# A change to a kernel

A Trainium2 kernel in Tile. Each change is traced through the code before it is run; then its result is given, and at the end why.

## The inputs

From the reference program:

~~~python
D_MODEL = 2048
BATCH = 1
SEQ = 512
DEPTH = 2
GRID_W = 64
CTX_LEN = 256
D_MIX = D_MODEL
NORM_EPS = 1e-6
D_A = D_MIX // 4
A_HEADS = 4
A_HEAD_DIM = D_A // A_HEADS
A_CHUNK = 128
D_B = D_MIX // 4
B_HEADS = 4
B_KEY_DIM = D_B // B_HEADS
B_VAL_DIM = D_B // B_HEADS
B_CHUNK = 64
D_C = D_MIX // 2
C_HEADS = 4
C_HEAD_DIM = D_C // C_HEADS // 2
C_VAL_DIM = 2 * C_HEAD_DIM
Q_BLOCK = 128
ROPE_THETA = 10000.0
ROPE_AXIS_DIM = C_HEAD_DIM // 2
D_IN = 3 * D_A + 5 * D_B + 4 * D_C
kernel_name = 'hybrid_gmlp_hgrn2_diffattn_dit_trunk'
_drawn_inputs = setup_inputs
def setup_inputs(seed: int = 0) -> dict:
    key = jax.random.key(seed)
    ks = jax.random.split(key, 20)
    f32 = jnp.float32
    def nrm(k, shape, s):
        return jax.random.normal(k, shape, f32) * s
    return {
        'x': nrm(ks[0], (BATCH, SEQ, D_MODEL), 1.0),
        'c': nrm(ks[1], (BATCH, D_MODEL), 1.0),
        'ctx': nrm(ks[2], (BATCH, CTX_LEN, D_MODEL), 1.0),
        'c_ctx': nrm(ks[3], (D_MODEL,), 1.0),
        'ada_w': nrm(ks[4], (DEPTH, D_MODEL, 3 * D_MODEL), 0.5 * D_MODEL ** -0.5),
        'ada_b': nrm(ks[5], (DEPTH, 3 * D_MODEL), 0.02),
        'norm_w': 1.0 + nrm(ks[6], (DEPTH, D_MODEL), 0.02),
        'w_in': nrm(ks[7], (DEPTH, D_MODEL, D_IN), D_MODEL ** -0.5),
        'gmlp_ln_w': 1.0 + nrm(ks[8], (DEPTH, D_A), 0.02),
        'gmlp_ln_b': nrm(ks[9], (DEPTH, D_A), 0.02),
        'gmlp_ws': nrm(ks[10], (DEPTH, A_HEADS, A_CHUNK, A_CHUNK), A_CHUNK ** -0.5),
        'gmlp_bs': 1.0 + nrm(ks[11], (DEPTH, A_HEADS, A_CHUNK), 0.02),
        'hgrn_lower_bounds': nrm(ks[12], (2, DEPTH, D_B), 0.1),
        'hgrn_norm_w': 1.0 + nrm(ks[13], (DEPTH, B_VAL_DIM), 0.02),
        'diff_lambda': nrm(ks[14], (DEPTH, 4, C_HEAD_DIM), 0.1),
        'diff_subln_w': 1.0 + nrm(ks[15], (DEPTH, C_VAL_DIM), 0.02),
        'w_out': nrm(ks[16], (DEPTH, D_MIX, D_MODEL), D_MIX ** -0.5),
        'final_norm_w': 1.0 + nrm(ks[17], (D_MODEL,), 0.02),
    }
def setup_inputs(seed=0):
    import zlib
    import numpy as np
    out = dict(_drawn_inputs(seed))
    spreads = {}
    factors = {'norm_w': 8.0,
     'gmlp_ln_w': 8.0,
     'gmlp_ln_b': 8.0,
     'gmlp_bs': 8.0,
     'hgrn_lower_bounds': 64.0,
     'hgrn_norm_w': 64.0,
     'diff_subln_w': 64.0,
     'final_norm_w': 8.27}
    for name, (base, spread) in spreads.items():
        noise = np.random.default_rng([zlib.crc32(name.encode()), seed]).standard_normal(out[name].shape)
        drawn = base * np.exp(spread * noise) if base else spread * noise
        out[name] = jnp.asarray(drawn.astype(out[name].dtype))
    for name, factor in factors.items():
        out[name] = (out[name] * factor).astype(out[name].dtype)
    return out
~~~

## The kernel

This version passes the check below. Parts that the changes do not touch are left out, as marked.

~~~python
import math
from contextlib import ExitStack
import numpy as np
import concourse.bass as bass
import concourse.tile as tile
from concourse import mybir
from concourse.masks import make_identity
from concourse._compat import with_exitstack
F32 = mybir.dt.float32
F32R = mybir.dt.float32r
U8 = mybir.dt.uint8
BF16 = mybir.dt.bfloat16
AF = mybir.ActivationFunctionType
ALU = mybir.AluOpType
AX = mybir.AxisListType
PSUM = bass.MemoryType.PSUM
DRAM = bass.MemoryType.DRAM
P = 128
D = 2048
KT = D // P
LAT = 512
CTX = 256
T = LAT + CTX
NCH = T // P
NLAT = LAT // P
DEPTH = 2
EPS = 1e-6
SCALE = 128 ** -0.5
LEVELS = 7
MASKS = 5
FWD = (4, 5, 0, 1, 2, 3)
BWD = (5, 4, 3, 2, 1, 0)
COL = dict(au=0, av=4, az=8, bq=12, bi=16, bff=20, bfb=24, bz=28, cq=32, ck=40, cv=48, cz=56)
TOK = (16, 48, 52, 4)
PACK = dict(sel=2, ada_b=96, norm_w=32, hnorm=2, ln_w=8, ln_b=8, subln=4, dlam=8, lbs=16, fnorm=16, masks=MASKS * 32)
def view(t, offset, dims):
    return bass.AP(t.tensor, t.offset + offset, [list(t.ap[0])] + [list(d) for d in dims])
# ... lines 38 to 42 left out
):
    nc = tc.nc
    V, S, G = nc.vector, nc.scalar, nc.gpsimd
    cp = ctx.enter_context(tc.tile_pool(name="cp", bufs=1))
    ap = ctx.enter_context(tc.tile_pool(name="ap", bufs=1))
    wp = ctx.enter_context(tc.tile_pool(name="wp", bufs=1))
    gp = ctx.enter_context(tc.tile_pool(name="gp", bufs=1))
    sp = ctx.enter_context(tc.tile_pool(name="sp", bufs=3))
    ps = ctx.enter_context(tc.tile_pool(name="ps", bufs=1, space=PSUM))
    dp = ctx.enter_context(tc.tile_pool(name="dp", bufs=1, space=DRAM))
    uid = [0]
    pinned = [True]
    pinned_pe = [False]
    class PE:
        @staticmethod
        def kept(i):
            if pinned_pe[0]:
                tc.keep_in_program_order(i)
            return i
        @staticmethod
        def matmul(*args, **kw):
            return PE.kept(nc.tensor.matmul(*args, **kw))
        @staticmethod
        def transpose(*args, **kw):
            return PE.kept(nc.tensor.transpose(*args, **kw))
    def load(dst, src):
        i = nc.sync.dma_start(dst, src)
        if pinned[0]:
            tc.keep_in_program_order(i)
    def nm(s):
        uid[0] += 1
        return f"{s}_{uid[0]}"
    BUFS = dict(A6=2, B6=2, C6=2, K3=4, Q3=4, T3=4, WT=2)
    def g6(tag, dt=F32, shape=(P, 2, T)):
        return gp.tile(list(shape), dt, tag=tag, bufs=BUFS[tag], name=nm(tag))
    def g3(tag, dt=F32, shape=(P, T)):
        return gp.tile(list(shape), dt, tag=tag, bufs=BUFS[tag], name=nm(tag))
    def small(tag, shape, dt=F32, bufs=3):
        return sp.tile(list(shape), dt, tag=tag, bufs=bufs, name=nm(tag))
    def p_main(shape=(P, T)):
        return ps.tile(list(shape), F32, tag="pp", bufs=2, name=nm("pp"))
    def p_one(shape):
        return ps.tile(list(shape), F32, tag="a1", bufs=4, name=nm("a1"))
    def chunk_banks(n):
        return [(c, min(c + 4, n), p_one([P, 4, P])) for c in range(0, n, 4)]
    def const(name, shape, dt=F32):
        return cp.tile(list(shape), dt, tag=name, name=name)
    def load_const(name, src, shape, dt=F32):
        t = const(name, shape, dt)
        load(t, src)
        return t
# ... lines 94 to 101 left out
    cc_s = load_const("cc_s", cc, [P, KT, 2])
    sg_c = g3("T3", shape=(P, KT, 2))
    S.activation(sg_c, cc_s, AF.Sigmoid)
    V.tensor_tensor(cc_s, cc_s, sg_c, op=ALU.mult)
    sc = gp.tile([P, KT, 32], F32, tag="acc", bufs=1, name="sc")
    G.memset(sc, 0.0)
    V.tensor_copy(sc[:, :, 0:2], cc_s)
    def broadcast6(t2d, n):
        return view(t2d, 0, [[0, n], [1, P]])
    xslots = []
    def xslot_reset():
        xslots.clear()
    def xslot(i):
        if 8 <= i < 12:
            return g3("Q3")
        if i % 2 == 0:
            xslots.append(g6("A6" if i < 4 else "B6" if i < 8 else "C6"))
        return xslots[-1][:, i % 2, :]
    def square_into(acc, src, a, b, first, eng):
        if first:
            S.activation(acc[:, a:b], src[:, a:b], AF.Square)
            return
        sq = g3("T3")
        S.activation(sq[:, a:b], src[:, a:b], AF.Square)
        eng.tensor_tensor(acc[:, a:b], acc[:, a:b], sq[:, a:b], op=ALU.add)
    def rstd_broadcast(acc, rb, lo, hi):
        nt, n32 = (hi - lo) // P, (hi - lo) // 32
        pm = p_one([P, 8])
        if hi - lo > 2 * P:
            tr, dg = g3("T3"), g3("T3")
        else:
            both = gp.tile([P, 4 * P], F32, tag="acc", bufs=1, name=nm("acc"))
            tr, dg = both[:, : 2 * P], both[:, 2 * P :]
        V.transpose(tr[:, : hi - lo], acc[:, lo:hi])
        red = small("red", [P, T // 32], bufs=2)
# ... lines 137 to 168 left out
    parts, at = {}, 0
# ... lines 170 to 172 left out
    def per_layer(key):
        n = PACK[key] // DEPTH
        return [parts[key][:, l * n : (l + 1) * n] for l in range(DEPTH)]
# ... lines 176 to 193 left out
    def ada_src(l, nb, kt, n):
        return ada_w[l, nb, :, kt : kt + n, :]
    slots = [0]
    def ada_slot(n0):
        tags = ["K3"] * 4
        if n0 < 12:
            tags = tags + [f"{w}{i}" for i in range(12, 16) for w in ("hi", "lo")]
        else:
            tags = tags + ["A6", "A6", "B6", "B6"]
        slots[0] += 1
        tag = tags[slots[0] % len(tags)]
        if tag in BUFS:
            return g3(tag, shape=(P, 3, 256))
        return ap.tile([P, 3, 256], F32, tag=tag, bufs=1, name=nm("adaw"))
    def ada_pe(l, n0):
        pa = p_one([P, 260])
        kt = 0
        while kt < KT:
# ... lines 212 to 224 left out
            kt += nk
        sb = g3("T3", shape=(P, 256))
        V.tensor_copy(sb, pa[:, :256])
        pt = pa[:, 256:260].rearrange("p (n i) -> p n i", i=2)
# ... lines 229 to 231 left out
    def ada_dve(l, nb):
        acc = gp.tile([P, 2, 256], F32, tag="acc", bufs=1, name=nm("acc"))
        for kt in range(KT):
            if kt % 2 == 0:
                wt = wp.tile([P, 2, 256], F32, tag="adas", bufs=2, name=nm("adas"))
# ... lines 237 to 245 left out
            yield
        tr = g3("T3", shape=(P, 16, 32))
        V.transpose(tr.rearrange("p a b -> p (a b)"), acc.rearrange("p a b -> p (a b)"))
        red = small("red", [P, T // 32], bufs=2)
        V.tensor_reduce(red[:, :16], tr, axis=AX.X, op=ALU.add)
        return red
    def ada_close(l, nb, red):
        pt = p_one([P, 2, 2])
        for q in range(4):
            PE.matmul(
                pt[32 * q : 32 * q + 32, :, :],
                fold,
                view(red, q, [[4, 2], [8, 2]]),
                start=True,
                stop=True,
                tile_position=(0, 32 * q),
            )
        ada_finish(l, 2 * nb, 2, pt)
    def act_tiles(i):
        hi = ap.tile([P, T], F32R, tag=f"hi{i}", bufs=1, name=nm(f"hi{i}"))
        lo = ap.tile([P, T], F32R, tag=f"lo{i}", bufs=1, name=nm(f"lo{i}"))
        return hi, lo
    def h_tile(l, kt, x, rb, tiles=None, parts=((0, 0, LAT), (1, LAT, T))):
        hi, lo = tiles or act_tiles(kt)
        t = g3("T3")
        for i, a, b in parts:
            shift = adaT[l][:, kt, i : i + 1]
# ... lines 273 to 280 left out
    def split_into(hi, lo, src):
        S.copy(hi, src)
        V.tensor_tensor(lo, src, hi.bitcast(F32), op=ALU.subtract)
    def w_split(raw, spare=None):
        if spare == "adas":
            wh, wl = (wp.tile([P, 4, P], F32R, tag="adas", bufs=2, name=nm("ws")) for _ in range(2))
        elif spare:
            wh, wl = (g3(t, F32R, (P, 4, P)) for t in spare)
        else:
            wh = wp.tile([P, 4, P], F32R, tag="wh", bufs=5, name=nm("wh"))
            wl = wp.tile([P, 4, P], F32R, tag="wl", bufs=5, name=nm("wl"))
        split_into(wh, wl, raw)
        return wh, wl
    def weights(src):
        return [w_quarter(src, g) for g in range(4)]
    def w_quarter(src, g, spare=None):
        raw = wp.tile([P, 4, P], F32, tag="raw", bufs=5, name=nm("raw"))
        load(raw, src[:, 4 * g : 4 * g + 4, :])
        return w_split(raw, spare)
    def tok_weights(src):
        out = []
        for kt in range(KT):
            raw = wp.tile([P, 4, P], F32, tag="raw", bufs=5, name=nm("raw"))
            load(raw.rearrange("p c n -> p (c n)"), src[kt])
            out.append(w_split(raw))
        return out
    class TokGroup:
        def __init__(self, nch):
            self.nch = nch
            self.banks = [p_one([P, 512]) for _ in range(nch - 4)]
            for _ in range(2):
                pair = ps.tile([P, 2, 512], F32, tag="pp", bufs=2, name=nm("pp"))
                self.banks += [pair[:, 0, :], pair[:, 1, :]]
        def mm(self, ws, acts, split=0):
# ... lines 315 to 319 left out
            for step in steps:
                for kt, c in step:
# ... lines 322 to 324 left out
                    for i, (x, w) in enumerate(((hi, wh), (hi, wl), (lo, wh))):
                        PE.matmul(
                            self.banks[c],
                            x[:, cs],
                            w,
                            start=(kt == 0 and i == 0),
                            stop=(kt == KT - 1 and i == 2),
                            skip_group_check=True,
                        )
                yield
        def store(self, scr, func):
            for c, bank in enumerate(self.banks):
                t = g3("T3")
                if func == AF.Copy:
                    S.copy(t[:, :512], bank)
                else:
                    S.activation(t[:, :512], bank, func)
                S.dma_start(scr[:, c, :], t[:, :512])
    def mm_group(pt, wq, acts, g, ks=range(4), only=None):
        wh, wl = wq
        for dst, s in only or pt.ranges():
            shared = pt.host is not None and s.start == LAT
            for k in ks:
                kt = 4 * g + k
                hi, lo = acts[kt]
                for i, (w, a) in enumerate(((wh, hi), (wh, lo), (wl, hi))):
                    PE.matmul(
                        dst,
                        w[:, k, :],
                        a[:, s],
                        start=(kt == 0 and i == 0 and not shared),
                        stop=(kt == KT - 1 and i == 2),
                        skip_group_check=True,
                    )
    yscr = [[dp.tile([P, T], F32, tag=f"y{l}_{j}", name=f"y{l}_{j}") for j in range(12)] for l in range(DEPTH)]
    tscr = [[dp.tile([P, NCH, 512], F32, tag=f"t{l}_{g}", name=f"t{l}_{g}") for g in range(4)] for l in range(DEPTH)]
    xscr = [dp.tile([P, T], F32, tag=f"x1_{j}", name=f"x1_{j}") for j in range(KT)]
    rope_c = rope_s = mask_s = None
    sub_s, nlam, lb_s, oml_s = {}, {}, {}, {}
    def prepare():
        nonlocal mask_s
        mask_s = const("mask", [P, MASKS * 32], U8)
        V.tensor_copy(mask_s, parts["masks"])
    def prepare_rest():
        nonlocal rope_c, rope_s
        rope_c = load_const("rope_c", rope[0], [P, LAT])
        rope_s = load_const("rope_s", rope[1], [P, LAT])
        for l in range(DEPTH):
            lam_init = 0.8 - 0.6 * math.exp(-0.3 * l)
            s0 = const(f"sub{l}", [P, 2])
            V.tensor_scalar(s0, subw_s[l], 1.0 - lam_init, None, op0=ALU.mult)
            sub_s[l] = s0
            dl = dl_s[l]
            pr = small("lpr", [P, 2], bufs=1)
            V.tensor_tensor(pr, view(dl, 0, [[2, 2]]), view(dl, 1, [[2, 2]]), op=ALU.mult)
            pl = p_one([P, 2])
            PE.matmul(pl, ones, pr, start=True, stop=True)
            ex = small("lex", [P, 2], bufs=1)
            S.activation(ex, pl, AF.Exp)
            nl = const(f"nlam{l}", [P, 1])
            V.scalar_tensor_tensor(nl, ex[:, 1:2], -lam_init, ex[:, 0:1], op0=ALU.add, op1=ALU.subtract)
            nlam[l] = nl
        mx = small("lbm", [P, 2, 4], bufs=1)
        V.tensor_tensor(mx, lbt[:, :, 0, :], lbt[:, :, 1, :], op=ALU.max)
        e = g3("T3", shape=(P, 2, DEPTH, 4))
        for j in range(DEPTH):
            V.tensor_tensor(e[:, :, j, :], lbt[:, :, j, :], mx, op=ALU.subtract)
        S.activation(e, e, AF.Exp)
        sm = small("lbsum", [P, 2, 4], bufs=1)
        V.tensor_tensor(sm, e[:, :, 0, :], e[:, :, 1, :], op=ALU.add)
        rc = small("lbr", [P, 2, 4], bufs=1)
        V.reciprocal(rc, sm)
        for j in range(DEPTH):
            V.tensor_tensor(e[:, :, j, :], e[:, :, j, :], rc, op=ALU.mult)
        lb = const("lb1", [P, 2, 4])
        V.tensor_tensor(lb, e[:, :, 0, :], e[:, :, 1, :], op=ALU.add)
        V.tensor_tensor(lb, lb, e[:, :, 0, :], op=ALU.subtract)
        om = const("oml1", [P, 2, 4])
        V.tensor_scalar(om, lb, -1.0, 1.0, op0=ALU.mult, op1=ALU.add)
        lb_s[1], oml_s[1] = lb, om
    class Proj:
        def __init__(self, width, host=None):
            self.host = host
            if host is not None:
                self.parts = [(p_one([P, LAT]), 0, LAT)]
                if width > LAT:
                    self.parts.append((host.ap[:, T:], LAT, width))
            else:
                t = p_main((P, 2 * LAT))
                self.ap = t
                self.parts = [(t, 0, width)]
        def seg(self, n):
            for t, a, b in self.parts:
                if a < n:
                    e = min(b, n)
                    yield t[:, : e - a], slice(a, e)
        def ranges(self):
            for t, a, b in self.parts:
                for c in range(a, b, 512):
                    e = min(c + 512, b)
                    yield t[:, c - a : e - a], slice(c, e)
        def act(self, dst, func, n, scale=1.0):
            for src, s in self.seg(n):
                if func == AF.Copy:
                    S.copy(dst[:, s], src)
                else:
                    S.activation(dst[:, s], src, func, scale=scale)
        def mul(self, dst, other, n, w=None):
            for src, s in self.seg(n):
                if w is None:
                    V.tensor_tensor(dst[:, s], src, other[:, s], op=ALU.mult)
                else:
                    V.scalar_tensor_tensor(dst[:, s], src, w, other[:, s], op0=ALU.mult, op1=ALU.mult)
    class Layer:
        def __init__(self, l):
            self.l = l
            self.n = T if l < DEPTH - 1 else LAT
            self.nch = self.n // P
    def transpose_all(src, n):
        banks = chunk_banks(n)
        for a, b, pt in banks:
            for c in range(a, b):
                PE.transpose(pt[:, c - a, :], src[:, c * P : (c + 1) * P], ident)
        return banks
    class Hgrn:
        def __init__(self, L, hd):
            self.L, self.hd = L, hd
        def jobs(self):
            h = self.hd
            return [
                (COL["bff"] + h, True, lambda p: self.gate(p, 0)),
                (COL["bfb"] + h, True, lambda p: self.gate(p, 1)),
                (COL["bq"] + h, False, self.query),
                (COL["bz"] + h, False, self.last),
            ]
        def gate(self, p, d):
            l = self.L.l
            if d == 0:
                self.F2 = g6("B6")
                self.K2 = g6("A6")
            f = self.F2[:, 1 - d, :]
            k = self.K2[:, d, :]
            p.act(f, AF.Sigmoid, T)
            p.act(k, AF.Sigmoid, T, scale=-1.0)
            if l > 0:
                om = oml_s[l][:, d, self.hd : self.hd + 1]
                lb = lb_s[l][:, d, self.hd : self.hd + 1]
                V.tensor_scalar(f, f, om, lb, op0=ALU.mult, op1=ALU.add)
                G.tensor_scalar(k, k, om, None, op0=ALU.mult)
        def query(self, p):
            self.silu_query(p)
            for _ in self.levels():
                pass
        def silu_query(self, p):
            sg = g3("T3")
            p.act(sg, AF.Sigmoid, self.L.n)
            self.q = g3("T3")
            p.mul(self.q, sg, self.L.n)
        def levels(self):
            L, q = self.L, self.q
            n, nch = L.n, L.nch
            F2, K2 = self.F2, self.K2
            self.Q2 = Q2 = g6("C6")
            V.tensor_tensor(Q2[:, :, :n], F2[:, :, :n], view(q, 0, [[0, 2], [1, n]]), op=ALU.mult)
            ks = g3("T3")
            G.tensor_tensor(ks[:, :n], K2[:, 0, :n], K2[:, 1, :n], op=ALU.add)
            self.SC = SC = g3("K3", shape=(P, NCH, P))
            compact = SC[:, :nch, 0:32]
            yield
            pt = p_one([P, NCH, 32])
            for c in range(nch):
                for j in range(4):
                    cs = slice(c * P + 32 * j, c * P + 32 * j + 32)
                    PE.matmul(
                        pt[32 * j : 32 * j + 32, c, :],
                        ks[:, cs],
                        q[:, cs],
                        start=True,
                        stop=True,
                        tile_position=(0, 32 * j),
                    )
            V.tensor_tensor(compact, pt[:, :nch, :], view(fold, 0, [[0, nch], [1, 32]]), op=ALU.mult)
            Tb = g6("K3", shape=(P, 2, T // 2))
            tot, stride = F2, T
            other, ostride = Tb, T // 2
            for lv in range(LEVELS):
                m = 1 << lv
                km = g3("T3")
                S.copy(
                    km[:, :n].rearrange("p (j h i) -> p j h i", h=2, i=m),
                    view(K2, 0, [[2 * m, n // (2 * m)], [T + m, 2], [1, m]]),
                )
                yield
                w = max(m, 32)
                pt = p_one([P, NCH, w])
                for c in range(nch):
                    for j in range(P // w):
                        if m < 32:
                            rhs = view(Q2, c * P + 32 * j, [[2 * m, 16 // m], [T + m, 2], [1, m]])
                        else:
                            rhs = view(Q2, (1 - j % 2) * T + c * P + w * (j ^ 1), [[1, w]])
                        PE.matmul(
                            pt[w * j : w * j + w, c, :],
                            km[:, c * P + w * j : c * P + w * j + w],
                            rhs,
                            start=True,
                            stop=True,
                            tile_position=(0, w * j),
                        )
                if m < 32:
                    V.copy_predicated(compact, view(mask_s, lv * 32, [[0, nch], [1, 32]]), pt[:, :nch, :])
                else:
                    for j in range(P // w):
                        S.copy(SC[w * j : w * j + w, :nch, w * (j ^ 1) : w * (j ^ 1) + w], pt[w * j : w * j + w, :nch, :])
                if m == 16:
                    for j in range(1, 4):
                        S.copy(SC[32 * j : 32 * j + 32, :nch, 32 * j : 32 * j + 32], SC[32 * j : 32 * j + 32, :nch, 0:32])
                J, Jq = T // (2 * m), n // (2 * m)
                qv = view(Q2, 0, [[T + m, 2], [2 * m, Jq], [1, m]])
                V.tensor_tensor(qv, qv, view(tot, 1, [[stride - 1, 2], [2, Jq], [0, m]]), op=ALU.mult)
                kf = view(K2, 0, [[2 * m, J], [1, m]])
                G.tensor_tensor(kf, kf, view(tot, stride + 1, [[2, J], [0, m]]), op=ALU.mult)
                kb = view(K2, T + m, [[2 * m, J], [1, m]])
                G.tensor_tensor(kb, kb, view(tot, 0, [[2, J], [0, m]]), op=ALU.mult)
                G.tensor_tensor(
                    view(other, 0, [[ostride, 2], [1, J]]),
                    view(tot, 0, [[stride, 2], [2, J]]),
                    view(tot, 1, [[stride, 2], [2, J]]),
                    op=ALU.mult,
                )
                tot, other = other, tot
                stride, ostride = ostride, stride
            self.tot, self.tstride = tot, stride
            self.Kt = []
            for d in range(2):
                yield
                kt = g3("Q3", shape=(P, NCH, P))
                for a, b, pt in transpose_all(K2[:, d, :], NCH):
                    S.copy(kt[:, a:b, :], pt[:, : b - a, :])
                self.Kt.append(kt)
        def last(self, p):
            self.out_gate(p)
            return self.value
        def value(self):
            self.vt = g3("K3", shape=(P, NCH, P))
            load(self.vt, tscr[self.L.l][0][:, :, self.hd * P : (self.hd + 1) * P])
            self.mix()
            return self.finish
        def mix(self):
            L, vt = self.L, self.vt
            states = []
            for d, order in ((0, FWD), (1, BWD)):
                banks = chunk_banks(NCH)
                pk = lambda c: banks[c // 4][2][:, c % 4, :]
                for c in order[:-1]:
                    PE.matmul(pk(c), self.Kt[d][:, c, :], vt[:, c, :], start=True, stop=True)
                st = g3("Q3", shape=(P, NCH, P))
                for i in range(NCH - 1):
                    c, nx = order[i], order[i + 1]
                    if i == 0:
                        V.tensor_copy(st[:, nx, :], pk(c))
                    else:
                        tt = view(self.tot, (1 - d) * self.tstride + c, [[1, 1]])
                        V.scalar_tensor_tensor(
                            st[:, nx, :], st[:, c, :], tt, pk(c), op0=ALU.mult, op1=ALU.add
                        )
                states.append(st)
            self.o = o = g3("WT", shape=(P, NCH, P))
            ms = small("hms", [P, 8])
            for c in range(L.nch):
                po = p_one([P, P])
                cs = slice(c * P, (c + 1) * P)
                ops = [(self.SC[:, c, :], vt[:, c, :])]
                if c != FWD[0]:
                    ops.append((self.Q2[:, 1, cs], states[0][:, c, :]))
                if c != BWD[0]:
                    ops.append((self.Q2[:, 0, cs], states[1][:, c, :]))
                for i, (a, b) in enumerate(ops):
                    PE.matmul(po, a, b, start=(i == 0), stop=(i == len(ops) - 1))
                V.tensor_copy(o[:, c, :], po)
                junk = small("junk", [P, 256], BF16, bufs=1)
                S.activation(junk[:, :P], po, AF.Square, accum_out=ms[:, c : c + 1])
            nch = L.nch
            V.tensor_scalar(ms[:, :nch], ms[:, :nch], 1.0 / P, EPS, op0=ALU.mult, op1=ALU.add)
            rs = small("hrs", [P, 8])
            G.tensor_tensor(rs[:, :nch], ms[:, :nch], mhalf[:, :nch], op=ALU.pow)
            V.tensor_tensor(o[:, :nch, :], o[:, :nch, :], view(rs, 0, [[1, nch], [0, P]]), op=ALU.mult)
        def out_gate(self, p):
            L = self.L
            n, nch = L.n, L.nch
            sg = g3("T3")
            p.act(sg, AF.Sigmoid, n)
            self.y = g3("WT")
            p.mul(self.y, sg, n, hn_s[L.l][:, 0:1])
        def finish(self):
            L, y = self.L, self.y
            n, nch = L.n, L.nch
            y3 = y.rearrange("p (a b) -> p a b", b=P)
            for a, b, pt in transpose_all(self.o.rearrange("p a b -> p (a b)"), nch):
                V.tensor_tensor(y3[:, a:b, :], y3[:, a:b, :], pt[:, : b - a, :], op=ALU.mult)
            load(yscr[L.l][self.hd][:, :n], y[:, :n])
    class Attn:
        def __init__(self, L, hd):
            self.L, self.hd = L, hd
            self.k, self.q = [None, None], [None, None]
        def jobs(self):
            h = 2 * self.hd
            out = []
            for key, ctxn, fn in (("cz", False, self.out_gate), ("ck", True, self.key), ("cq", False, self.query)):
                for m in range(2):
                    out.append((COL[key] + h + m, ctxn, lambda p, m=m, fn=fn: fn(p, m)))
            return out
        def rotate(self, pt, n, tag):
            p = pt.ap
            sw = g3("T3")
            for a, b in ((0, 32), (32, 0), (64, 96), (96, 64)):
                S.copy(sw[a : a + 32, :LAT], p[b : b + 32, :LAT])
            r = g3("T3")
            V.tensor_tensor(r[:, :LAT], p[:, :LAT], rope_c, op=ALU.mult)
            if n > LAT:
                S.copy(r[:, LAT:n], p[:, LAT:n])
            V.tensor_tensor(sw[:, :LAT], sw[:, :LAT], rope_s, op=ALU.mult)
            V.tensor_tensor(r[:, :LAT], r[:, :LAT], sw[:, :LAT], op=ALU.add)
            hi, lo = g3(tag, F32R), g3(tag, F32R)
            split_into(hi[:, :n], lo[:, :n], r[:, :n])
            return hi, lo
        def key(self, p, m):
            self.k[m] = self.rotate(p, T, "K3")
        def value(self):
            self.vh = g6("A6", F32R, (P, NCH, 2 * P))
            self.vl = g6("A6", F32R, (P, NCH, 2 * P))
            raw = self.vl.bitcast(F32)
            at = (self.hd % 2) * 2 * P
            load(raw, tscr[self.L.l][1 + self.hd // 2][:, :, at : at + 2 * P])
            for a, b in ((0, 3), (3, NCH)):
                split_into(self.vh[:, a:b, :], self.vl[:, a:b, :], raw[:, a:b, :])
        def out_gate(self, p, m):
            n = self.L.n
            if m == 0:
                self.g = g6("B6")
            sg = g3("T3")
            p.act(sg, AF.Sigmoid, n)
            p.mul(self.g[:, m, :], sg, n, sub_s[self.L.l][:, m : m + 1])
        def query(self, p, m):
            self.q[m] = self.rotate(p, self.L.n, "Q3")
            if m == 0:
                self.value()
            if m == 1:
                nq = self.L.nch
                st = [self.scores(0)]
                for qt in range(nq):
                    if qt + 1 < nq:
                        st.append(self.scores(qt + 1))
                    self.mix(qt, *st[qt])
                for mm in range(2):
                    load(yscr[self.L.l][4 + 2 * self.hd + mm][:, : self.L.n], self.g[:, mm, : self.L.n])
        def scores(self, qt):
            l = self.L.l
            k0 = 0 if qt < NLAT else LAT
            nk = T - k0
            c0 = k0 // P
# ... lines 686 to 750 left out
    class Gmlp:
        def __init__(self, L):
            self.L = L
            self.s = [None] * 4
            self.u = [None] * 4
            self.y = [None] * 4
        def jobs(self):
            u, z = (
                [(COL[key] + h, False, lambda p, h=h, fn=fn: fn(p, h)) for h in range(4)]
                for key, fn in (("au", self.up), ("az", self.out_gate))
            )
            return u + z
        def value(self):
            L = self.L
            nch = L.nch
            self.vt = [g6("A6", shape=(P, 3, 512)) for _ in range((nch + 2) // 3)]
            self.cst = g6("C6", shape=(P, 3, 512))
            load(self.cst[:, 0, :], ws[L.l])
            load(self.cst[:, 1, :], bs[L.l].to_broadcast([P, 512]))
            for i, vt in enumerate(self.vt):
                e = min(3, nch - 3 * i)
                load(vt[:, :e, :], tscr[L.l][3][:, 3 * i : 3 * i + e, :])
        def mix(self):
            L = self.L
            l, n, nch = L.l, L.n, L.nch
            mv = small("mv", [P, NCH, 2], bufs=1)
            for c in range(nch):
                st = small("bst", [P, 6])
                V.bn_stats(st, self.vt[c // 3][:, c % 3, :])
                V.bn_aggr(mv[:, c, :], st)
            ve = small("ve", [P, 8], bufs=1)
            V.tensor_scalar(ve[:, :nch], mv[:, :nch, 1], EPS, None, op0=ALU.add)
            rs = small("lrs", [P, 8], bufs=1)
            G.tensor_tensor(rs[:, :nch], ve[:, :nch], mhalf[:, :nch], op=ALU.pow)
            for c in range(nch):
                v = self.vt[c // 3][:, c % 3, :]
                V.tensor_scalar(v, v, mv[:, c, 0:1], rs[:, c : c + 1], op0=ALU.subtract, op1=ALU.mult)
            prs = p_one([P, 512])
            PE.matmul(prs, ones, self.cst[:, 0, :], start=True, stop=True)
            for h in range(4):
                hs = slice(h * P, (h + 1) * P)
                b = self.cst[:, 1, hs]
                V.scalar_tensor_tensor(b, prs[:, hs], lnb_s[l][:, h : h + 1], b, op0=ALU.mult, op1=ALU.add)
            for h in range(4):
                hs = slice(h * P, (h + 1) * P)
                s = g3("Q3", shape=(P, NCH, P))
                for a, b, pt in chunk_banks(nch):
                    for c in range(a, b):
                        PE.matmul(
                            pt[:, c - a, :], self.vt[c // 3][:, c % 3, hs], self.cst[:, 0, hs], start=True, stop=True
                        )
                    V.scalar_tensor_tensor(
                        s[:, a:b, :],
                        pt[:, : b - a, :],
                        lnw_s[l][:, h : h + 1],
                        broadcast6(self.cst[:, 1, hs], b - a),
                        op0=ALU.mult,
                        op1=ALU.add,
                    )
                self.s[h] = s.rearrange("p a b -> p (a b)")
                G.tensor_tensor(self.s[h][:, :n], self.s[h][:, :n], self.u[h][:, :n], op=ALU.mult)
        def up(self, p, h):
            n = self.L.n
            if h == 0:
                pair = g6("B6")
                self.u[:2] = [pair[:, 0, :], pair[:, 1, :]]
            elif h > 1:
                self.u[h] = g3("K3")
            p.act(self.u[h], AF.Gelu, n)
            if h == 0:
                self.value()
            if h == 3:
                self.mix()
        def out_gate(self, p, h):
            n = self.L.n
            sg = g3("T3")
            p.act(sg, AF.Sigmoid, n)
            p.mul(sg, sg, n)
            y = self.s[h]
            V.tensor_tensor(y[:, :n], y[:, :n], sg[:, :n], op=ALU.mult)
            self.y[h] = y
    LEAD = 4
    AHEAD = 2
    AT = (4, 6)
    HEAD = 2
    CH = (1, 2)
    GM = (2, 3)
    TAILM = 2
    LASTW = (None, ("K3", "K3"), ("K3", "K3"), "adas")
    EARLY = 3
    TOKLAST = 4
    TOKFILL = (2, 2, 2, 3)
    LEVEL = 4
    SPLIT = 4
    LATE = 10
    TAILK = 2
    PREP = 16
    FILL = dict(Hgrn=8, Attn=7, Gmlp=4, Out=7)
    def advance(fill, n):
        for _ in range(n):
            if next(fill, 0) == 0:
                break
    def run_layer(l, xs, rb, pre, fillers, chain=None, ahead=()):
        L = Layer(l)
        units = [Hgrn(L, h) for h in range(4)] + [Attn(L, h) for h in range(4)]
        units[0].sibling, units[2].sibling = units[1], units[3]
        gm = Gmlp(L)
        units.append(gm)
        owner = [u for u in units for j in u.jobs()]
        jobs = [j for u in units for j in u.jobs()]
        width = lambda j: T if (j[1] or L.n == T) else LAT
        acts = []
        lead = jobs[:LEAD]
        fetch = lambda j: weights(w_in[l, j[0]])
        pts = []
        for i, j in enumerate(lead):
            pts.append(Proj(width(j), host=pts[i - 2] if i >= 2 else None))
        for g in range(4):
            qs = [w_quarter(w_in[l, j[0]], g) for j in lead]
            if chain is not None and g == 0:
                for part in ((0, 0, LAT), (1, LAT, T)):
                    for k in range(4):
                        if part[0] == 0:
                            acts.append(ahead[k] if k < len(ahead) else h_tile(l, k, xs[k], rb, parts=[part]))
                        else:
                            h_tile(l, k, xs[k], rb, acts[k], [part])
                        for i in (2, 3, 0, 1):
                            rng = [(d, c) for d, c in pts[i].ranges() if c.start == part[1]]
                            if rng:
                                mm_group(pts[i], qs[i], acts, g, [k], rng)
                        if part[0] == 0 and k in CH:
                            next(chain, None)
                continue
            for k in range(4):
                kt = 4 * g + k
                pre(kt + AHEAD)
                acts.append(h_tile(l, kt, xs[kt], rb))
                if kt < KT - TAILK:
                    for i in (0, 1, 2, 3) if l == 0 else (2, 3, 0, 1):
                        mm_group(pts[i], qs[i], acts, g, range(k, k + 1))
        for i in (0,2,1,3):
            mm_group(pts[i], qs[i], acts, 3, range(4 - TAILK, 4))
        n = L.n
        def out_act(pos):
            hi, lo = act_tiles(pos)
            if pos < 12:
                raw = g3("T3")
                load(raw[:, :n], yscr[l][pos][:, :n])
            else:
                raw = gm.y[pos - 12]
            split_into(hi[:, :n], lo[:, :n], raw[:, :n])
            return hi, lo
        rest = jobs[LEAD:]
        nxt = tok_weights(w_tok[l, 0])
        u0 = units[0]
        u0.gate(pts[0], 0)
        u0.silu_query(pts[2])
        u0.gate(pts[1], 1)
        u0.out_gate(pts[3])
        lv = u0.levels()
        next(lv)
        at = 0
        pinned[0] = False
        pinned_pe[0] = True
        for i in range(4):
            pt = TokGroup(NCH if i < 3 else L.nch)
            for _ in pt.mm(nxt, acts, SPLIT if i == 0 else 0):
                at += 1
                if at % LEVEL == 0:
                    next(lv, None)
                advance(fillers, TOKFILL[at % 4])
            nxt = tok_weights(w_tok[l, i + 1]) if i < 3 else fetch(rest[0])
            pt.store(tscr[l][i], AF.Copy if i < 3 else AF.Gelu)
        pinned_pe[0] = False
        late = []
        for i, j in enumerate(rest):
            pt = Proj(width(j))
            for g in range(4):
                mm_group(pt, nxt[g], acts, g)
            nxt = fetch(rest[i + 1]) if i + 1 < len(rest) else weights(w_out[l, 0])
            if i == len(rest) - 1:
                outs = [out_act(pos) for pos in range(EARLY)]
            late = [fn() for fn in late if fn is not None]
            late.append(j[2](pt))
            if i == 0:
                if l == 0:
                    prepare_rest()
                late.append(u0.value())
            if i + 2 < len(rest):
                advance(fillers, FILL[type(owner[i + LEAD]).__name__])
        acts = outs + [out_act(pos) for pos in range(EARLY, KT)]
        xslot_reset()
        xs2 = []
        acc = g3("WT")
        def x_load(m):
            x = xslot(m)
            load(x[:, :n], (xT[m] if l == 0 else xscr[m])[:, :n])
            return x
        def x_update(m, x, src, a, b, eng):
            i = 1 if a >= LAT else 0
            V.scalar_tensor_tensor(
                x[:, a:b], src, adaT[l][:, 2 * KT + m, i : i + 1], x[:, a:b], op0=ALU.mult, op1=ALU.add
            )
            if eng is not None:
                square_into(acc, x, a, b, m == 0, eng)
        for m in range(KT - TAILM):
            pt = Proj(n)
            x = x_load(m)
            for g in range(4):
                mm_group(pt, nxt[g], acts, g)
            nxt = weights(w_out[l, m + 1])
            for a, b in ((0, LAT), (LAT, n)):
                if a < b:
                    x_update(m, x, pt.ap[:, a:b], a, b, None)
            square_into(acc, x, 0, n, m == 0, G)
            if l < DEPTH - 1:
                load(xscr[m], x)
            else:
                G.tensor_scalar(x[:, :n], x[:, :n], fn_s[:, m : m + 1], None, op0=ALU.mult)
            advance(fillers, FILL["Out"] if m < KT - 3 else 1000 if m == KT - 3 else 0)
            xs2.append(x)
        last = list(range(KT - TAILM, KT))
        ws_last = [nxt, [w_quarter(w_out[l, KT - 1], g, LASTW[g]) for g in range(4)]][2 - TAILM :]
        xs2 += [x_load(m) for m in last]
        pts = [Proj(n) for m in last]
        rb = g3("WT")
        half = LAT if n > LAT else LAT // 2
        for lo, hi in ((0, half), (half, n)):
            dst = slice(0, hi - lo) if lo == 0 else slice(LAT, LAT + hi - lo)
            steps = [(g, j) for j in range(TAILM) for g in range(4)]
            if lo > 0:
                if l < DEPTH - 1:
                    steps.sort()
                pinned_pe[0] = True
            for at, (g, j) in enumerate(steps):
                if lo > 0 and at in AT:
                    next(chain, None)
                if lo > 0 and at == AT[-1] and l < DEPTH - 1:
                    ahead = [h_tile(l + 1, k, xs2[k], rb, parts=[(0, 0, LAT)]) for k in range(HEAD)]
                mm_group(pts[j], ws_last[j][g], acts, g, only=[(pts[j].ap[:, dst], slice(lo, hi))])
                if g == 3:
                    x_update(last[j], xs2[last[j]], pts[j].ap[:, dst], lo, hi, V)
            pinned_pe[0] = False
            chain = rstd_broadcast(acc, rb, lo, hi)
            next(chain)
        if l == DEPTH - 1:
            for _ in chain:
                pass
            pairs = list(xslots)
            for h, (lo, hi) in enumerate(((0, half), (half, n))):
                for m in range(KT):
                    x = xs2[m]
                    if m in last:
                        V.scalar_tensor_tensor(
                            x[:, lo:hi], x[:, lo:hi], fn_s[:, m : m + 1], rb[:, lo:hi], op0=ALU.mult, op1=ALU.mult
                        )
                    else:
                        eng = G if m % GM[h] == GM[h] - 1 else V
                        eng.tensor_tensor(x[:, lo:hi], x[:, lo:hi], rb[:, lo:hi], op=ALU.mult)
                    if 8 <= m < 12:
                        load(out[m][:, lo:hi], x[:, lo:hi])
                    elif m % 2:
                        load(out[m - 1 : m + 1, :, lo:hi].rearrange("c p n -> p c n"), pairs[m // 2 - m // 12 * 2][:, :, lo:hi])
        else:
            for m in last:
                load(xscr[m], xs2[m])
            return xs2, rb, chain, ahead
    load(pk, pack)
    xs = []
    acc = g3("WT")
    for kt in range(KT):
        x = xslot(kt)
        load(x, xT[kt])
        square_into(acc, x, 0, T, kt == 0, V)
        xs.append(x)
    def pre0(i):
        if i < KT:
            ada_pe(0, KT * (i % 2) + i - i % 2)
        if i == PREP:
            prepare()
    pre0(0)
    rb = g3("WT")
    for _ in rstd_broadcast(acc, rb, 0, T):
        pass
    for i in range(1, AHEAD):
        pre0(i)
    def fill():
        late = None
        for l, b0 in ((0, 16), (1, 0)):
            for b in range(b0, 24):
                steps = ada_dve(l, b)
                for _ in range(LATE):
                    next(steps)
                    yield
                if late is not None:
                    ada_close(*late)
                late = (l, b, (yield from steps))
        ada_close(*late)
    xs, rb, chain, ahead = run_layer(0, xs, rb, pre0, fill())
    run_layer(1, xs, rb, lambda g: None, iter(()), chain, ahead)
def _rope_tables():
    f = np.float32
    rows = LAT // 64
    row_ids = np.repeat(np.arange(rows, dtype=f), 64)
    col_ids = np.tile(np.arange(64, dtype=f), rows)
    inv = (f(10000.0) ** (-np.arange(0, 64, 2, dtype=f) / f(64))).astype(f)
    cos, sin = np.zeros((P, LAT), f), np.zeros((P, LAT), f)
    for base, ids in ((0, row_ids), (64, col_ids)):
        ang = (inv[:, None] * ids[None, :]).astype(f)
# ... lines 1060 to 1063 left out
def _level_masks():
    s, t = np.arange(P)[:, None] % 32, np.arange(32)[None, :]
    m = np.zeros((P, MASKS, 32), np.float32)
    for lv in range(MASKS):
        b = 1 << lv
        m[:, lv, :] = (s // (2 * b) == t // (2 * b)) & (s // b != t // b)
    return m
# ... lines 1071 to 1075 left out
    def cols(v, n):
        return v.reshape(v.shape[:-1] + (n, P)).swapaxes(-1, -2)
    def wtiles(w):
        l, k, n = w.shape
        return w.reshape(l, k // P, P, n // P, P).transpose(0, 3, 2, 1, 4)
# ... lines 1081 to 1108 left out
def kernel(**inputs):
    import concourse.bacc as _bacc
    from concourse.bass_utils import run_bass_kernel_spmd as _run
    nc = _bacc.Bacc("TRN2", target_bir_lowering=False, num_devices=1, dynamic_dma_scratch_size=1024)
    arrays, args = {}, []
    for name, a in _layouts(inputs).items():
        arrays[f"in_{name}_dram"] = a
        args.append(
            nc.dram_tensor(f"in_{name}_dram", a.shape, mybir.dt.from_np(a.dtype), kind="ExternalInput").ap()
        )
    args.append(nc.dram_tensor("out_0_dram", (KT, P, LAT), F32, kind="ExternalOutput").ap())
    with tile.TileContext(nc, schedule_with_timeline_sim=True) as tc:
        trunk(tc, *args)
    r = _run(nc, [arrays], core_ids=[0])
    got = r.results[0]["out_0_dram"]
    return np.ascontiguousarray(got.reshape(D, LAT).T).reshape(1, LAT, D)
~~~

## The check

Each version is built for the chip and then run in the instruction-level simulator with its race detector on. The run must end, and the outputs must be finite and agree with the reference within bounds. A version can fail by a data race, a semaphore race, a deadlock, NaN or inf, wrong values, a read of memory that it has not written, or a refusal by the build. The simulator fills memory that was never written with NaN and refuses most reads of bytes that still belong to an earlier tile. Tile gives a tile its slot at its first write; tiles of one tag take their slots in the order in which the code first writes them, while other ready work may be reordered; a deadlock over slots is found when the kernel is built.

## Change 1, to the kernel above

~~~diff
--- before.py
+++ after.py
@@ -473,8 +473,7 @@
                 G.tensor_scalar(k, k, om, None, op0=ALU.mult)
         def query(self, p):
             self.silu_query(p)
-            for _ in self.levels():
-                pass
+            return self, self.levels()
         def silu_query(self, p):
             sg = g3("T3")
             p.act(sg, AF.Sigmoid, self.L.n)
@@ -564,7 +563,6 @@
                 self.Kt.append(kt)
         def last(self, p):
             self.out_gate(p)
-            return self.value
         def value(self):
             self.vt = g3("K3", shape=(P, NCH, P))
             load(self.vt, tscr[self.L.l][0][:, :, self.hd * P : (self.hd + 1) * P])
@@ -841,6 +839,8 @@
     TOKLAST = 4
     TOKFILL = (2, 2, 2, 3)
     LEVEL = 4
+    QUARTER = {T: 4.2, LAT: 2.7}
+    PACE = {T: 6.2, LAT: 5.2}
     SPLIT = 4
     LATE = 10
     TAILK = 2
@@ -894,7 +894,7 @@
         def out_act(pos):
             hi, lo = act_tiles(pos)
             if pos < 12:
-                raw = g3("T3")
+                raw = g3("K3" if pos >= EARLY and pos % 3 == 2 else "T3")
                 load(raw[:, :n], yscr[l][pos][:, :n])
             else:
                 raw = gm.y[pos - 12]
@@ -922,16 +922,34 @@
             nxt = tok_weights(w_tok[l, i + 1]) if i < 3 else fetch(rest[0])
             pt.store(tscr[l][i], AF.Copy if i < 3 else AF.Gelu)
         pinned_pe[0] = False
-        late = []
+        late, ready, active, room = [], [], None, 0
         for i, j in enumerate(rest):
             pt = Proj(width(j))
             for g in range(4):
+                pinned_pe[0] = active is not None
                 mm_group(pt, nxt[g], acts, g)
+                if active is not None:
+                    room += QUARTER[width(j)]
+                    if room >= PACE[L.n]:
+                        room -= PACE[L.n]
+                        if next(active[1], 0) == 0:
+                            ready.append(active[0])
+                            active = None
+                pinned_pe[0] = False
             nxt = fetch(rest[i + 1]) if i + 1 < len(rest) else weights(w_out[l, 0])
             if i == len(rest) - 1:
                 outs = [out_act(pos) for pos in range(EARLY)]
             late = [fn() for fn in late if fn is not None]
-            late.append(j[2](pt))
+            got = j[2](pt)
+            if got is not None:
+                if active is not None:
+                    for _ in active[1]:
+                        pass
+                    ready.append(active[0])
+                active, room = got, 0
+                next(active[1])
+            late += [u.value() for u in ready]
+            ready.clear()
             if i == 0:
                 if l == 0:
                     prepare_rest()
~~~

### Trace

**1. The hunks in order.**
- `query` now returns `self, self.levels()`: a suspended generator instead of one run to its end. Tags C6, T3, K3, Q3 and PSUM a1 are touched later and in pieces.
- `last` no longer returns `self.value`, so its result is None.
- `QUARTER` and `PACE` are new constants keyed by width T=768 or LAT=512.
- `out_act`: for pos 5, 8 and 11 `raw` comes from K3 instead of T3.
- Job loop: `active`, `ready` and `room` are added. Generator steps run between `mm_group` calls with PE order pinned, and `u.value()` runs after the job that saw the generator end.

**2. Job indices.** `units` is four Hgrn, four Attn, then Gmlp. `LEAD = 4` removes all of Hgrn 0. So `rest` is: u1 = 0..3 (bff, bfb, bq, bz), u2 = 4..7, u3 = 8..11, then the first Attn at 12 (cz0), 13 (cz1), 14 (ck0), 15 (ck1), 16 (cq0), 17 (cq1). Queries of u1, u2 and u3 come at i=2, 6 and 10.

**3. Are the return values handled?** `gate`, `last`, `key` and both `out_gate` versions return None, as does the printed Attn `query`. Only the Hgrn `query` gives a pair. The Gmlp functions return None as well. `late` therefore holds `finish` methods only, from `u0.value()` and from `ready`. `next(active[1], 0) == 0` is true only at exhaustion, because a bare `yield` gives None. This closes.

**4. How many steps has a generator?** `levels` yields once after `compact = ...`, seven times in `for lv in range(LEVELS)`, and twice in `for d in range(2)`: ten yields. `next(active[1])` takes the first. Nine further calls reach the others, and the tenth ends it. In layer 0, `L.n` is T, so every width is T. Each group adds 4.2, and a step costs 6.2. The tenth step needs 62 units: 14 groups give 58.8 and 15 give 63.0. The generator ends at the 15th group after its query. The first step comes at group 2 (8.4 ≥ 6.2), a middle one, the fifth, at group 8 (33.6 ≥ 31).

From i=2 that is i=6, g=2; from i=6 it is i=10, g=2; from i=10 it is i=14, g=2. The forced drain in `if active is not None` is not needed in layer 0.

**5. C6 (two slots): do Q2 tiles overlap too far?** At i=6 the job runs before `late += [u.value() for u in ready]`, so u2 writes Q2 while u1's Q2 still awaits `mix`. That is two live tiles. Q2 of u0 was last read by `u0.value()` at i=0. The same holds at i=10 with u2 and u3. It fits.

**6. B6 and A6 (two slots each).** At i=4 u2's `gate` takes F2 and K2 while u1's are in use: two live. At i=8 u1's were finished at i=6. At i=12 Attn's `self.g = g6("B6")` joins u3's F2, with u2's finished by i=10. A6 for Attn's `value` comes at i=16, after u3's transposes. These fit.

**7. T3 (four slots): are `q` and `ks` held too long?** Both are last read by the compact matmuls in the first resumed step, at i=3, g=1. Between creation and that step only the fillers of i=2 can add T3 tiles. `ada_dve` makes its `tr` once per block after at least its KT yields; eight steps can create at most one or so. Two slots stay for such passing tiles. It fits on the printed lines.

**8. WT (two slots).** u1's y is made at i=3, o at i=6; `finish` runs in the `late` line at i=7, ahead of u2's `out_gate`, which makes the next y. The pair is never exceeded. For u3 the y is from i=11 and o would come at i=14.

**9. K3 (`K3=4`): u1 and u2.** Each Hgrn unit holds SC and Tb and then vt. `tot` begins as F2 and is swapped seven times, an odd number, so `self.tot` is Tb; `mix` reads it through `view(self.tot, ...)`. SC is read in `mix` as `self.SC[:, c, :]`. At i=6 the job is u2's `query`: its `self.SC = SC = g3("K3", ...)` is called, but its first write, `V.tensor_tensor(compact, ...)`, lies after the yield. Then u1's vt is loaded: live are SC1, Tb1, vt1. `mix` follows and ends all three. At i=10 the same counts apply. These close.

**10. K3: u3 at i=14.** What does the job do there? It is ck0, with `self.rotate(p, T, "K3")`. In `rotate`, `hi, lo = g3(tag, F32R), g3(tag, F32R)` are written at once by `split_into`. At that point SC3 and Tb3 are live, because `u3.value()` has not been emitted. The four slots hold SC3, Tb3, hi0 and lo0.

Only after `got = j[2](pt)` does `late += [u.value() for u in ready]` run. `value` does `self.vt = g3("K3", ...)` and `load(self.vt, tscr...)`: a fifth tile on four slots.

**11. Can any of the four be freed before vt3 is written?**
- SC3 is released after the `mix` matmuls `(self.SC[:, c, :], vt[:, c, :])`, which need vt3.
- Tb3 is released after the `V.scalar_tensor_tensor(st..., tt, pk(c), ...)` steps, whose `pk(c)` is `matmul(pk(c), self.Kt[d][:, c, :], vt[:, c, :])`: vt3 again.
- hi0 and lo0 are stored in `self.k[0]` for the attention scores. `scores` is only called from `query` with m=1, at i=17, after `self.q[1]` is made. Its body is left out in part, but its query operands come from `rotate(..., "Q3")` at i=16 and 17.

Could attention run ahead and release hi0? The two `st` tiles of u3's `mix` carry tag Q3 and are first written, in code order, before the query's Q3 tiles. Tiles of one tag are first written in code order, and the first `st` write is `V.tensor_copy(st[:, nx, :], pk(c))`, which needs vt3. So the queries cannot get a slot. The ck1 keys are K3 tiles after vt3 and are held as well. Reordering cannot break the circle.

**12. Was the old order free of this?** Formerly `last` of u3 at i=11 returned `value`, run by the `late` line at i=12, so vt3 was loaded and `mix` emitted before ck0. The removed return is exactly what kept SC3 and Tb3 out of the way.

**13. Remaining places, briefly.**
- Q3 before i=14: Kt3's two tiles and two `st` tiles make four. It fits.
- Layer 1 has widths T for gates and keys and LAT elsewhere, with pace 5.2; it is built later and cannot undo layer 0.
- `out_act` on K3 comes after the keys are done; `raw` is loaded before `split_into` reads it.
- PE pinning adds order among matmuls whose inputs come from earlier code; no reversed wait is visible.

**14. Weighing.** The K3 circle in layer 0 does not depend on timing: the step count is fixed by constants, and vt3 waits for SC3, Tb3, hi0 or lo0, each of which waits for vt3. The forecast is a deadlock over slots, found when the kernel is built, before any value is compared. No race or uninitialised read precedes it.

Verdict before the run: it deadlocks (chance of passing: 4 in 100).

### Result

The version deadlocked.

~~~text
DeadlockException: Deadlock detected!
Tile A6_1472_9211 (needed by I-9212, InstDMACopy from kernel.py::69) is waiting for a slot of tag 'A6' of pool 'gp' (bufs=2); all of that tag's slots are held by A6_1195_7792, A6_1196_7793.
Tile K3_1126_7383 (needed by I-7384, InstDMACopy from kernel.py::69) is waiting for a slot of tag 'K3' of pool 'gp' (bufs=4); all of that tag's slots are held by K3_1028_6593, K3_1124_7379, K3_1125_7380, K3_996_6414.
Tile red_1364_8429 (needed by I-8430, InstTensorReduce from kernel.py::250) is waiting for a slot of tag 'red' of pool 'sp' (bufs=2); all of that tag's slots are held by red_1077_6982, red_1172_7632.
Tile T3_1383_8570 (needed by I-8571, InstActivation from kernel.py::431) is waiting for a slot of tag 'T3' of pool 'gp' (bufs=4); all of that tag's slots are held by T3_1168_7621, T3_1192_7783, T3_1215_7952, T3_1363_8427.
Tile acc_1406_8740 (needed by I-8743, InstTensorScalarPtr from kernel.py::241) is waiting for a slot of tag 'acc' of pool 'gp' (bufs=1); all of that tag's slots are held by acc_1365_8431.
Tile adas_1426_8888 (needed by I-8889, InstDMACopy from kernel.py::69) is waiting for a slot of tag 'adas' of pool 'wp' (bufs=2); all of that tag's slots are held by adas_1407_8741, adas_1408_8747.
Tile pp_1409_8751 (needed by I-8752, InstMatmult from kernel.py::64) is waiting for a slot of tag 'pp' of pool 'ps' (bufs=2); all of that tag's slots are held by pp_1369_8448, pp_1388_8600.
Tile wh_1414_8856 (needed by I-8858, InstTensorCopy from kernel.py::282) is waiting for a slot of tag 'wh' of pool 'wp' (bufs=5); all of that tag's slots are held by wh_1390_8699, wh_1393_8705, wh_1396_8711, wh_1399_8717, wh_1411_8850.
Tile raw_1436_9015 (needed by I-9016, InstDMACopy from kernel.py::69) is waiting for a slot of tag 'raw' of pool 'wp' (bufs=5); all of that tag's slots are held by raw_1413_8854, raw_1416_8860, raw_1419_8866, raw_1430_9003, raw_1433_9009.
[cut]
~~~

## Trying a fix

Steps 10 and 11 found it: K3_1126 is vt3; K3_996, K3_1028, K3_1124 and K3_1125 are SC3, Tb3, hi0, lo0. Layer 1 repeats it, ending at i=15. A repair must finish u3 and emit `value` before the first key's `rotate`; reordering alone cures only layer 0.

~~~diff
--- before.py
+++ after.py
@@ -941,4 +941,11 @@
                 outs = [out_act(pos) for pos in range(EARLY)]
             late = [fn() for fn in late if fn is not None]
+            if active is not None and j[1] and isinstance(owner[i + LEAD], Attn):
+                for _ in active[1]:
+                    pass
+                ready.append(active[0])
+                active = None
+            late += [u.value() for u in ready]
+            ready.clear()
             got = j[2](pt)
             if got is not None:
@@ -949,6 +956,4 @@
                 active, room = got, 0
                 next(active[1])
-            late += [u.value() for u in ready]
-            ready.clear()
             if i == 0:
                 if l == 0:
~~~

At i=14 both layers now emit vt3 and `mix` before ck0: K3 holds three tiles, all released by earlier code when the keys need slots. Layer 1 drains its one remaining step there. WT peaks at y3 and o3, Q3 at two Kt and two st tiles; u1 and u2 still end at i=6 and i=10. The remaining risk is a fault in left-out attention lines or a pinned order that the deadlock hid; both look less likely than a pass. Chance of passing: 86 in 100.

The patched version passed the check.

The patched version builds and agrees with the reference in the simulator; it was not run on a chip. The patch cures the circle. The "must" before the run is too strict: the rule asks only that vt3 not come after four K3 tiles that are all held until its use, and this patch is one way to meet it. It gives up layer 1's overlap of u3's last step, and puts u1's and u2's `value` before the next unit's `query`, which this fault did not need. No run tested either hunk or layer 1's circle alone; by the counts, neither layer takes the drain under `if got is not None`.

## Why change 1 failed

The check's rule decides the case: tiles of one tag are first written in code order. With `K3=4`, a tile must not come after four that are all held until it has been used. Before the change two things protected u3: `query` ran `levels()` to its end, and `last` returned `self.value`, so vt was loaded at i=12, ahead of the keys.

On a chip. The build stops while the instructions are being ordered, so no program exists and nothing reaches a chip.

On a chip. The build stops while the instructions are being ordered, so no program exists and nothing reaches a chip.

The trace in hindsight. Steps 10 and 11 decided it, with step 4's count of fifteen groups, which recounts correctly. Step 3 is false in "holds `finish` methods only": `late = [fn() for fn in late if fn is not None]` also leaves the None that `finish` returns; the guard skips it, so nothing follows. Step 7 rests partly on left-out lines of `ada_dve` and `ada_finish`, step 11 on the partly printed `scores`.

Step 12 says too much in "exactly what kept SC3 and Tb3 out of the way": running `levels()` to its end in `query` was needed too, and the patched version passes without the return. Step 13 is false in "Q3 before i=14": the resumes that make Kt3's two tiles are the ninth and tenth, at groups fourteen and fifteen, so these tiles and the two `st` tiles all come at i=14; the count of four stands. The patched version keeps the K3 choice for `raw` in `out_act` and passed, so step 13's remark on it is borne out there. Its layer 1 remark misses the same circle in that layer: the sixteen groups of i=11 to i=14 give 49.2 of the 52 units needed, so u3 would end only at i=15, where ck1's first key tile would already be the fifth.

To carry over. When work that ran at once is spread over later jobs, count, for each layer, the job in which it ends. Then check whether a tile it still has to write comes, in its tag's order, after as many tiles as the tag has slots, its own and a later unit's, all held until that tile has been used.
